# A change to a kernel

A Trainium2 kernel in Tile. Each change is traced through the code before it is run; then its result is given, and at the end why.

## The inputs

From the reference program:

~~~python
D_MODEL = 1024
BATCH = 1
SEQ = 1024
DEPTH = 2
N_MIXERS = 2
N_A_LAYERS = (DEPTH + 1) // 2
N_B_LAYERS = DEPTH // 2
DN_HEADS = 8
DN_HEAD_DIM = 128
DN_KEY = DN_HEADS * DN_HEAD_DIM
DN_VAL = DN_HEADS * DN_HEAD_DIM
DN_QKV = 2 * DN_KEY + DN_VAL
DN_IN = DN_QKV + DN_VAL + 2 * DN_HEADS
DN_CONV = 4
DN_CHUNK = 64
CF_CH = D_MODEL
CF_KERNEL = 31
FF_DIM = 4 * D_MODEL
ALPHA = (2.0 * DEPTH) ** 0.25
BETA_INIT = (8.0 * DEPTH) ** -0.25
N_MOD = 6
LN_EPS = 1e-5
RMS_EPS = 1e-6
L2_EPS = 1e-6
kernel_name = "hybrid_gdn_conformer_deepnorm_adaln"
_drawn_inputs = setup_inputs
def setup_inputs(seed: int = 0) -> dict:
    key = jax.random.key(seed)
    ks = jax.random.split(key, 24)
    nrm = jax.random.normal
    f32 = jnp.float32
    x = nrm(ks[0], (BATCH, SEQ, D_MODEL), f32)
    c = nrm(ks[1], (BATCH, D_MODEL), f32)
    ada_w = nrm(ks[2], (DEPTH, D_MODEL, N_MOD * D_MODEL), f32) * (0.1 * D_MODEL ** -0.5)
    ada_b = nrm(ks[3], (DEPTH, N_MOD * D_MODEL), f32) * 0.01
    ln_g = 1.0 + 0.01 * nrm(ks[4], (DEPTH, 2, D_MODEL), f32)
    ln_b = 0.01 * nrm(ks[5], (DEPTH, 2, D_MODEL), f32)
    dn_w_in = nrm(ks[6], (N_A_LAYERS, D_MODEL, DN_IN), f32) * D_MODEL ** -0.5
    dn_conv_w = nrm(ks[7], (N_A_LAYERS, DN_CONV, DN_QKV), f32) * DN_CONV ** -0.5
    dn_a_log = jnp.log(jax.random.uniform(ks[8], (N_A_LAYERS, DN_HEADS), f32, 1.0, 16.0))
    dt = jnp.exp(jax.random.uniform(ks[9], (N_A_LAYERS, DN_HEADS), f32, float(np.log(1e-3)), float(np.log(1e-1))))
    dn_dt_bias = dt + jnp.log(-jnp.expm1(-dt))
    dn_norm_w = 1.0 + 0.01 * nrm(ks[10], (N_A_LAYERS, DN_HEAD_DIM), f32)
    dn_w_out = nrm(ks[11], (N_A_LAYERS, DN_VAL, D_MODEL), f32) * (BETA_INIT * DN_VAL ** -0.5)
    cf_w_in = nrm(ks[12], (N_B_LAYERS, D_MODEL, 2 * CF_CH), f32) * D_MODEL ** -0.5
    cf_dw_w = nrm(ks[13], (N_B_LAYERS, CF_KERNEL, CF_CH), f32) * CF_KERNEL ** -0.5
    cf_dw_b = 0.01 * nrm(ks[14], (N_B_LAYERS, CF_CH), f32)
    cf_ln_g = 1.0 + 0.01 * nrm(ks[15], (N_B_LAYERS, CF_CH), f32)
    cf_ln_b = 0.01 * nrm(ks[16], (N_B_LAYERS, CF_CH), f32)
    cf_w_out = nrm(ks[17], (N_B_LAYERS, CF_CH, D_MODEL), f32) * (BETA_INIT * CF_CH ** -0.5)
    ff_w1 = nrm(ks[18], (DEPTH, D_MODEL, FF_DIM), f32) * D_MODEL ** -0.5
    ff_w2 = nrm(ks[19], (DEPTH, FF_DIM, D_MODEL), f32) * (BETA_INIT * FF_DIM ** -0.5)
    return {"x": x, "c": c, "ada_w": ada_w, "ada_b": ada_b, "ln_g": ln_g, "ln_b": ln_b,
            "dn_w_in": dn_w_in, "dn_conv_w": dn_conv_w, "dn_a_log": dn_a_log,
            "dn_dt_bias": dn_dt_bias, "dn_norm_w": dn_norm_w, "dn_w_out": dn_w_out,
            "cf_w_in": cf_w_in, "cf_dw_w": cf_dw_w, "cf_dw_b": cf_dw_b, "cf_ln_g": cf_ln_g,
            "cf_ln_b": cf_ln_b, "cf_w_out": cf_w_out, "ff_w1": ff_w1, "ff_w2": ff_w2}
def setup_inputs(seed=0):
    import zlib
    import numpy as np
    out = dict(_drawn_inputs(seed))
    spreads = {}
    factors = {'ada_b': 4.273,
     'ln_g': 2.77,
     'dn_norm_w': 36.327,
     'cf_dw_b': 8.0,
     'cf_ln_g': 64.0,
     'cf_ln_b': 64.0,
     'ln_b': 6.63}
    for name, (base, spread) in spreads.items():
        noise = np.random.default_rng([zlib.crc32(name.encode()), seed]).standard_normal(out[name].shape)
        drawn = base * np.exp(spread * noise) if base else spread * noise
        out[name] = __import__('jax').numpy.asarray(drawn.astype(out[name].dtype))
    for name, factor in factors.items():
        out[name] = (out[name] * factor).astype(out[name].dtype)
    return out
~~~

## The kernel

This version passes the check below.

~~~python
from contextlib import ExitStack
import numpy as np
import concourse.bass as bass
import concourse.tile as tile
from concourse import mybir
from concourse._compat import with_exitstack
F32 = mybir.dt.float32
F32R = mybir.dt.float32r
AF = mybir.ActivationFunctionType
ALU = mybir.AluOpType
PSUM = bass.MemoryType.PSUM
DRAM = bass.MemoryType.DRAM
P = 128
D = 1024
S = 1024
KT = D // P
HALF = 512
NH = 8
NCH = S // P
NC2 = NCH // 2
CONV = 4
CFK = 31
FF = 4096
ALPHA = 4.0 ** 0.25
LN_EPS = 1e-5
RMS_EPS = 1e-6
L2_EPS = 1e-6
NB = 16
SKEW0 = 4
SKEW1 = 5
C_ADAB = 0
C_LNG = C_ADAB + 96
C_LNB = C_LNG + 32
C_CONV = C_LNB + 32
C_NORM = C_CONV + 96
C_DW = C_NORM + 1
C_DWB = C_DW + 8 * CFK
C_CG = C_DWB + 8
C_CB = C_CG + 8
NCOLS = C_CB + 8
K_ID = 0
K_TRI = 1
K_STR = 2
K_LOW = 3
NCONST = 4
CONSTW = NCONST * P + NB * NB + 8
_mark = lambda s: None
@with_exitstack
def tile_hybrid(ctx, tc, xT, c, adaT, cols, rows, gates, w_gate, w_dn, w_dno, w_cf, w_cfo,
                w_1, w_2, consts, out):
    nc = tc.nc
    ve, sc, te, gp = nc.vector, nc.scalar, nc.tensor, nc.gpsimd
    uid = [0]
    def nm(s):
        uid[0] += 1
        return f"{s}_{uid[0]}"
    class Bufs:
        def __init__(self, name, **tags):
            self.stack = ExitStack()
            self.pool, self.tags = self.stack.enter_context(tc.tile_pool(name=name, bufs=1)), tags
        def __call__(self, tag, n=HALF, dt=F32, p=P):
            return self.pool.tile([p, n] if isinstance(n, int) else [p] + n, dt, name=nm(tag), tag=tag,
                                  bufs=self.tags.get(tag, 1))
        def close(self):
            self.stack.close()
    cb = Bufs("const")
    hb = Bufs("act", tz=3, lo=20)
    wb = Bufs("weights", raw=3, whi=2, wlo=2)
    sm = Bufs("small", st=2, mv=2, rs=2, nb=2, ssn=2, nk=2, br2=6, eq=6, gl=6, ss=3, Rt=2, vt=2)
    dr = ctx.enter_context(tc.tile_pool(name="dr", bufs=1, space=DRAM))
    pstack = ExitStack()
    banks = {}
    def psum_phase(**tags):
        pstack.close()
        banks["pool"] = pstack.enter_context(tc.tile_pool(name=nm("psum"), bufs=1, space=PSUM))
        banks.update(tags)
    def bank(tag):
        return banks["pool"].tile([P, HALF], F32, name=nm(tag), tag=tag, bufs=banks[tag])
    psum_phase(pd=2, pp=2, pi0=1, pi1=1, ps=2)
    def blk(j):
        return slice(j * P, (j + 1) * P)
    def half_of(hf):
        return slice(hf * HALF, (hf + 1) * HALF)
    mod = [[cb(f"mod{l}_{j}", KT) for j in range(6)] for l in range(2)]
    condb = cb("condb", D)
    def raw_tile(ap):
        raw = wb("raw", 1024)
        nc.sync.dma_start(raw, ap)
        return raw
    def ada(l, j, k):
        raw = raw_tile(adaT[l, j * KT + k])
        ve.tensor_tensor_reduce(out=raw, in0=raw, in1=condb, op0=ALU.mult, op1=ALU.add,
                                scale=1.0, scalar=0.0, accum_out=mod[l][j][:, k:k + 1])
        a = C_ADAB + l * 48 + j * KT + k
        m = mod[l][j][:, k:k + 1]
        ve.scalar_tensor_tensor(m, m, 1.0 if j in (1, 2, 4, 5) else 0.0, col[:, a:a + 1], op0=ALU.add, op1=ALU.add)
    ada_left = [(0, j, k) for j in (2, 3, 4, 5) for k in range(KT)] + [(1, j, k) for j in range(6) for k in range(KT)]
    def ada_some(n):
        for _ in range(min(n, len(ada_left))):
            ada(*ada_left.pop(0))
    def load_w(ap):
        raw = raw_tile(ap)
        hi = wb("whi", 1024, F32R)
        sc.copy(hi, raw)
        lo = wb("wlo", 1024, F32R)
        ve.tensor_tensor(lo, raw, hi.bitcast(F32), op=ALU.subtract)
        return hi, lo
    def mm3(ps, w, off, acts):
        n = len(acts)
        for i, (ah, al) in enumerate(acts):
            s_ = slice(off + i * P, off + (i + 1) * P)
            te.matmul(ps, lhsT=w[0][:, s_], rhs=ah, start=(i == 0), stop=False)
            te.matmul(ps, lhsT=w[0][:, s_], rhs=al, start=False, stop=False)
            te.matmul(ps, lhsT=w[1][:, s_], rhs=ah, start=False, stop=(i == n - 1))
    H = [[None] * KT, [None] * KT]
    AX = [[None] * KT, [None] * KT]
    def ax_tile(k, hf):
        return hb(f"ax{k}_{hf}")
    def lo_of(lo, x32, hi):
        ve.tensor_tensor(lo, x32, hi.bitcast(F32), op=ALU.subtract)
    def put_h(k, hf, hi_op, x32):
        hi, lo = hb(f"hh{k}_{hf}", dt=F32R), hb("lo", dt=F32R)
        hi_op(hi)
        lo_of(lo, x32, hi)
        H[hf][k] = (hi, lo)
    def power(o, i, e):
        gp.tensor_tensor(o, i, expo[e][:, 0:i.shape[1]], op=ALU.pow)
    def resid(ps, k, hf, g):
        ve.scalar_tensor_tensor(AX[hf][k], ps, g[:, k:k + 1], AX[hf][k], op0=ALU.mult, op1=ALU.add)
    _mark('ada0')
    nc.sync.dma_start(condb, c.broadcast_to([P, D]))
    sc.activation(condb, condb, AF.Silu)
    col = cb("col", NCOLS)
    nc.sync.dma_start(col, cols)
    def h0(k, hf):
        t = hb("tz")
        nc.sync.dma_start(t, xT[k][:, half_of(hf)])
        s_, b_ = mod[0][1][:, k:k + 1], mod[0][0][:, k:k + 1]
        x32 = hb("tz")
        sc.activation(x32, t, AF.Identity, bias=b_, scale=s_)
        put_h(k, hf, lambda hi: sc.activation(hi, t, AF.Identity, bias=b_, scale=s_), x32)
    for k in range(KT):
        ada(0, 0, k)
        ada(0, 1, k)
        h0(k, 0)
    kcl = cb("kcl", CONSTW)
    nc.sync.dma_start(kcl, consts)
    kc = kcl[:, 0:NCONST * P].rearrange("p (n m) -> p n m", m=P)
    low16 = kc[:, K_LOW, :]
    eye = kcl[:, NCONST * P:NCONST * P + NB * NB]
    blk_mask = kcl[:, NCONST * P + NB * NB:]
    gate_c = cb("gate_c", [2, NH])
    nc.sync.dma_start(gate_c, gates.rearrange("(o a) h -> o a h", o=1).broadcast_to([P, 2, NH]))
    ident = kc[:, K_ID, :]
    ones = cb("ones", 1)
    gp.memset(ones, 1.0)
    expo = {}
    for e in (0.5, -0.5):
        expo[e] = cb(nm("expo"), NC2)
        gp.memset(expo[e], e)
    dp = Bufs("dnp")
    db = Bufs("dn", pre=2, k=4, q=4, v=2, NT=2, VT=2, W=2, A=2, X=2, T=1, Xc=2)
    VC = [P, NC2, P]
    GS = [P, NH, NC2]
    nea = dp("nea", NH)
    sc.activation(nea, gate_c[:, 0, :], AF.Exp)
    ve.tensor_scalar(nea, nea, -1.0, None, op0=ALU.mult)
    hist = dp("hist", [24, CONV - 1])
    gp.memset(hist, 0.0)
    states = [dp(f"S{h}", P) for h in range(NH)]
    beta, gam, negam, kdec, gdr = {}, {}, {}, {}, {}
    def v3(t):
        return t.rearrange("p (c m) -> p c m", m=P)
    def bc_col(t2d):
        return t2d.unsqueeze(2).broadcast_to(VC)
    def flat(t):
        return t.rearrange("p h c -> p (h c)")
    def token_gates(hf):
        gw = load_w(w_gate)
        ps = bank("pd")
        mm3(ps, gw, 0, H[hf])
        gt = hb("tz")
        sc.copy(gt[0:16, :], ps[0:16, :])
        gps = bank("pp")
        for j in range(NC2):
            te.transpose(gps[:, j * 16:(j + 1) * 16], gt[0:16, blk(j)], ident[0:16, 0:16])
        gv = gps[:, 0:64].rearrange("p (c t h) -> p t h c", t=2, h=NH)
        def tile_(name):
            return dp(f"{name}{hf}", [NH, NC2])
        b_, gx, gy, gz, gq, gcol = [tile_(n) for n in ("beta", "gx", "gy", "gz", "gq", "gcol")]
        sc.activation(b_, gv[:, 0], AF.Sigmoid)
        ve.tensor_tensor(gx, gv[:, 1], gate_c[:, 1, :].unsqueeze(2).broadcast_to(GS), op=ALU.add)
        ve.tensor_scalar(gy, gx, -1.0, None, op0=ALU.mult)
        ve.tensor_tensor(gy, gx, gy, op=ALU.min)
        sc.activation(gy, gy, AF.Exp)
        ve.tensor_scalar(gz, gy, 2.0, None, op0=ALU.add)
        ve.reciprocal(gz, gz)
        ve.tensor_mul(gy, gy, gz)
        ve.tensor_mul(gz, gy, gy)
        ve.tensor_scalar(gq, gz, 2.0 / 19.0, 2.0 / 17.0, op0=ALU.mult, op1=ALU.add)
        for t_ in range(15, 0, -2):
            ve.tensor_mul(gq, gq, gz)
            ve.tensor_scalar(gq, gq, 2.0 / t_, None, op0=ALU.add)
        ve.tensor_mul(gq, gq, gy)
        ve.scalar_tensor_tensor(gq, gx, 0.0, gq, op0=ALU.max, op1=ALU.add)
        ve.tensor_tensor(gcol, gq, nea.unsqueeze(2).broadcast_to(GS), op=ALU.mult)
        n = NH * NC2
        ps = bank("pp")
        te.matmul(ps[:, 0:n], lhsT=kc[:, K_TRI, :], rhs=flat(gcol), start=True, stop=True)
        te.matmul(ps[:, n:2 * n], lhsT=kc[:, K_STR, :], rhs=flat(gcol), start=True, stop=True)
        gm, ng, kd = [tile_(x) for x in ("gam", "negam", "kdec")]
        ve.tensor_copy(flat(gm), ps[:, 0:n])
        sc.activation(flat(kd), ps[:, n:2 * n], AF.Exp)
        sc.activation(ng, gm, AF.Exp)
        ve.tensor_scalar(ng, ng, -1.0, None, op0=ALU.mult)
        ps = bank("pp")
        te.transpose(ps[0:n, 0:P], flat(gm), ident)
        grow = dp("grow", P, p=n)
        ve.tensor_copy(grow, ps[0:n, 0:P])
        d = dr.tile([NH, HALF], F32, name=nm("gdr"))
        nc.sync.dma_start(d.rearrange("h (c p) -> (h c) p", p=P), grow)
        beta[hf], gam[hf], negam[hf], kdec[hf], gdr[hf] = b_, gm, ng, kd, d
    def conv_tile(nt, hf, tag):
        w = load_w(w_dn[nt])
        ada_some(1)
        ps = bank("pd")
        mm3(ps, w, 0, H[hf])
        pre = db("pre", HALF + CONV - 1)
        gp.tensor_copy(pre[:, 0:CONV - 1], hist[:, nt, :])
        sc.copy(pre[:, CONV - 1:], ps)
        if hf == 0:
            gp.tensor_copy(hist[:, nt, :], pre[:, HALF:])
        a = db(tag)
        b_ = C_CONV + nt * CONV
        sc.activation(a, ps, AF.Copy, scale=col[:, b_ + 3:b_ + 4])
        for j in range(3):
            ve.scalar_tensor_tensor(a, pre[:, j:j + HALF], col[:, b_ + j:b_ + j + 1], a,
                                    op0=ALU.mult, op1=ALU.add)
        sc.activation(a, a, AF.Silu)
        return a
    def head_prep(h, hf, k, q, v):
        ps = bank("pp")
        for i, t in enumerate((k, q)):
            sq = db("sq")
            sc.activation(sq, t, AF.Square)
            for j in range(NC2):
                te.matmul(ps[:, i * NC2 + j:i * NC2 + j + 1], lhsT=sq[:, blk(j)], rhs=ones, start=True, stop=True)
        ssn = sm("ssn", [2, NC2])
        ve.tensor_scalar(flat(ssn), ps[:, 0:2 * NC2], L2_EPS, None, op0=ALU.add)
        nk = sm("nk", NC2)
        power(nk, ssn[:, 0, :], 0.5)
        br2 = sm("br2", NC2)
        ve.reciprocal(br2, ssn[:, 0, :])
        ve.tensor_mul(br2, br2, beta[hf][:, h, :])
        eq = sm("eq", NC2)
        ve.tensor_scalar(eq, ssn[:, 1, :], RMS_EPS * P, None, op0=ALU.mult)
        gb = db("gb")
        nc.sync.dma_start(gb, gdr[hf][h:h + 1, :].broadcast_to([P, HALF]))
        E = hb(f"ax{h % 3}_{1 - hf}")
        ve.tensor_tensor(v3(E), v3(gb), bc_col(gam[hf][:, h, :]), op=ALU.subtract)
        gp.affine_select(v3(E), v3(E), pattern=[[0, NC2], [1, P]], compare_op=ALU.is_ge, fill=-1.0e30,
                         base=0, channel_multiplier=-1)
        sc.activation(E, E, AF.Exp)
        sc.activation(gb, gb, AF.Exp)
        gl = sm("gl", NC2)
        gp.tensor_copy(gl, v3(gb)[:, :, P - 1])
        NT = db("NT")
        g = bank("pp")
        for j in range(NC2):
            te.matmul(g[:, blk(j)], lhsT=k[:, blk(j)], rhs=k[:, blk(j)], start=True, stop=True)
        for j in range(NC2):
            ve.scalar_tensor_tensor(NT[:, blk(j)], g[:, blk(j)], br2[:, j:j + 1], E[:, blk(j)],
                                    op0=ALU.mult, op1=ALU.mult)
        g = bank("pp")
        for j in range(NC2):
            te.matmul(g[:, blk(j)], lhsT=k[:, blk(j)], rhs=q[:, blk(j)], start=True, stop=True)
        ve.tensor_tensor(E, g, E, op=ALU.mult)
        ve.tensor_tensor(q, q, gb, op=ALU.mult)
        kd, vn = hb(f"ax{6 + h % 2}_{1 - hf}"), hb("lo")
        ps = bank("pp")
        for j in range(NC2):
            te.transpose(ps[:, blk(j)], k[:, blk(j)], ident)
        ve.tensor_tensor(v3(kd), v3(ps), bc_col(kdec[hf][:, h, :]), op=ALU.mult)
        ps = bank("pp")
        for j in range(NC2):
            te.transpose(ps[:, blk(j)], v[:, blk(j)], ident)
        ve.tensor_tensor(v3(vn), v3(ps), bc_col(nk), op=ALU.mult)
        return br2, eq, gl, E, kd, vn, NT
    def head_inv(h, hf, NT):
        pi = f"pi{h % 2}"
        d_in = dr.tile([P, HALF], F32, name=nm("d_in"), tag="d_in", bufs=2)
        nc.sync.dma_start(d_in, NT)
        A, X, T = db("A", [NB, NB], p=32), db("X", [NB, NB], p=32), db("T", [NB, NB], p=32)
        for ch in range(NC2):
            diag = bass.AP(d_in.tensor, d_in.offset + ch * P, [[NB * HALF + NB, 8], [HALF, NB], [1, NB]])
            nc.sync.dma_start(A[ch * 8:(ch + 1) * 8], diag)
        gp.tensor_copy(X, eye[0:32].rearrange("p (a b) -> p a b", a=NB))
        for i in range(NB - 1):
            sh = [32, i + 1, NB - 1 - i]
            t = T[:, 0:i + 1, i + 1:]
            ve.tensor_tensor(t, X[:, 0:i + 1, i:i + 1].broadcast_to(sh), A[:, i:i + 1, i + 1:].broadcast_to(sh),
                             op=ALU.mult)
            ve.tensor_tensor(X[:, 0:i + 1, i + 1:], X[:, 0:i + 1, i + 1:], t, op=ALU.subtract)
        d_out = dr.tile([32, NB * NB], F32, name=nm("d_out"), tag="d_out", bufs=2)
        nc.sync.dma_start(d_out, X.rearrange("p a b -> p (a b)"))
        Xc = db("Xc", [NC2, NB])
        nc.sync.dma_start(Xc, bass.AP(d_out.tensor, d_out.offset, [[NB, P], [8 * NB * NB, NC2], [1, NB]]))
        V, VT, W = hb(f"ax{3 + h % 3}_{1 - hf}"), db("VT"), db("W")
        sh = [P, NC2, 8, NB]
        ve.tensor_tensor(V.rearrange("p (c j b) -> p c j b", c=NC2, j=8), Xc.unsqueeze(2).broadcast_to(sh),
                         blk_mask.unsqueeze(1).unsqueeze(3).broadcast_to(sh), op=ALU.mult)
        def transposed(n):
            ps = bank(pi)
            for j in range(NC2):
                te.transpose(ps[0:n, j * n:(j + 1) * n], V[0:n, j * P:j * P + n], ident[0:n, 0:n])
            sc.copy(VT[0:n].rearrange("p (c m) -> p c m", c=NC2)[:, :, 0:n],
                    ps[0:n, 0:NC2 * n].rearrange("p (c m) -> p c m", c=NC2))
        def at(t, j, r, c, n):
            return t[r:r + n, j * P + c:j * P + c + n]
        transposed(P)
        ps = bank(pi)
        for j in range(NC2):
            te.matmul(ps[:, blk(j)], lhsT=NT[:, blk(j)], rhs=VT[:, blk(j)], start=True, stop=True)
        ve.tensor_tensor(v3(W), v3(ps), low16.unsqueeze(1).broadcast_to(VC), op=ALU.mult)
        ps = bank(pi)
        for j in range(NC2):
            te.matmul(ps[:, blk(j)], lhsT=W[:, blk(j)], rhs=V[:, blk(j)], start=True, stop=True)
        ve.tensor_tensor(V, V, ps, op=ALU.subtract)
        for b_, n in ((32, P), (64, 64)):
            transposed(n)
            w = bank(pi)
            for j in range(NC2):
                for r in range(0, P, 2 * b_):
                    te.matmul(at(w, j, r + b_, r, b_), lhsT=at(NT, j, r, r + b_, b_), rhs=at(VT, j, r, r, b_),
                              start=True, stop=True)
            for r in range(0, P, 2 * b_):
                sc.copy(v3(W)[r + b_:r + 2 * b_, :, r:r + b_], v3(w)[r + b_:r + 2 * b_, :, r:r + b_])
            x = bank(pi)
            for j in range(NC2):
                for r in range(0, P, 2 * b_):
                    te.matmul(at(x, j, r, r + b_, b_), lhsT=at(W, j, r + b_, r, b_), rhs=at(V, j, r + b_, r + b_, b_),
                              start=True, stop=True)
            for r in range(0, P, 2 * b_):
                sc.activation(v3(V)[r:r + b_, :, r + b_:r + 2 * b_], v3(x)[r:r + b_, :, r + b_:r + 2 * b_], AF.Copy,
                              scale=-1.0)
        return V
    def head_scan(h, hf, k, q, V, br2, eq, gl, E, kd, vn):
        o_tok = db("o")
        ss = sm("ss", NC2)
        St = states[h]
        for j in range(NC2):
            ch = hf * NC2 + j
            cs = blk(j)
            if ch == 0:
                Rt = vn[:, cs]
            else:
                pp = bank("ps")
                te.matmul(pp[:, 0:P], lhsT=k[:, cs], rhs=St, start=True, stop=True)
                Rt = sm("Rt", P)
                ve.scalar_tensor_tensor(Rt, pp[:, 0:P], negam[hf][:, h, j:j + 1], vn[:, cs], op0=ALU.mult, op1=ALU.add)
            pu = bank("ps")
            te.matmul(pu[:, 0:P], lhsT=V[:, cs], rhs=Rt, start=True, stop=True)
            vt = sm("vt", P)
            ve.tensor_scalar(vt, pu[:, 0:P], br2[:, j:j + 1], None, op0=ALU.mult)
            po = bank("ps")
            if ch:
                te.matmul(po[:, 0:P], lhsT=q[:, cs], rhs=St, start=True, stop=False)
            te.matmul(po[:, 0:P], lhsT=E[:, cs], rhs=vt, start=(ch == 0), stop=True)
            if ch < NCH - 1:
                pS = bank("ps")
                te.matmul(pS[:, 0:P], lhsT=kd[:, cs], rhs=vt, start=True, stop=True)
                if ch == 0:
                    ve.tensor_copy(St, pS[:, 0:P])
                else:
                    ve.scalar_tensor_tensor(St, St, gl[:, j:j + 1], pS[:, 0:P], op0=ALU.mult, op1=ALU.add)
            sc.copy(o_tok[:, cs], po[:, 0:P])
            sc.activation(po[:, 0:P], po[:, 0:P], AF.Square, accum_out=ss[:, j:j + 1])
        ve.scalar_tensor_tensor(ss, ss, 1.0 / P, eq, op0=ALU.mult, op1=ALU.add)
        power(ss, ss, -0.5)
        ve.tensor_tensor(v3(o_tok), v3(o_tok), bc_col(ss), op=ALU.mult)
        ps = bank("ps")
        for j in range(NC2):
            te.transpose(ps[:, blk(j)], o_tok[:, blk(j)], ident)
        AX[hf][h] = ax_tile(h, hf)
        sc.copy(AX[hf][h], ps)
    def head(h, hf):
        _mark(f'proj{hf}{h}')
        k, q, v = conv_tile(8 + h, hf, "k"), conv_tile(h, hf, "q"), conv_tile(16 + h, hf, "v")
        _mark(f'prep{hf}{h}')
        br2, eq, gl, E, kd, vn, NT = head_prep(h, hf, k, q, v)
        _mark(f'inv{hf}{h}')
        V = head_inv(h, hf, NT)
        _mark(f'scan{hf}{h}')
        head_scan(h, hf, k, q, V, br2, eq, gl, E, kd, vn)
    def out_gate(hf):
        for h in range(NH):
            w = load_w(w_dn[24 + h])
            ps = bank("pd")
            mm3(ps, w, 0, H[hf])
            z = hb("tz")
            sc.activation(z, ps, AF.Silu)
            ve.scalar_tensor_tensor(AX[hf][h], z, col[:, C_NORM:C_NORM + 1], AX[hf][h], op0=ALU.mult, op1=ALU.mult)
        for h in range(NH):
            put_h(h, hf, lambda hi: sc.copy(hi, AX[hf][h]), AX[hf][h])
    for hf in range(2):
        _mark(f'gates{hf}')
        token_gates(hf)
        for h in range(NH):
            head(h, hf)
            if hf == 0:
                _mark('h0B')
                h0(h, 1)
        _mark(f'z{hf}')
        out_gate(hf)
    db.close()
    dp.close()
    psum_phase(pd=4, pp=2, ps=2)
    lb = Bufs("ln", tl=2)
    def ln_tok(r, tt):
        st = sm("st", [2, 6])
        pss = []
        for g in range(2):
            ps = bank("pp")
            for j in range(4):
                te.transpose(ps[:, blk(j)], r[g * 4 + j][:, blk(tt)], ident)
            ve.bn_stats(st[:, g, :], ps)
            pss.append(ps)
        mv = sm("mv", 2)
        ve.bn_aggr(mv, st)
        rs = sm("rs", 1)
        gp.tensor_scalar(rs, mv[:, 1:2], LN_EPS, None, op0=ALU.add)
        power(rs, rs, -0.5)
        nb = sm("nb", 1)
        ve.scalar_tensor_tensor(nb, mv[:, 0:1], -1.0, rs, op0=ALU.mult, op1=ALU.mult)
        xn = [hb("lo"), hb("lo")]
        for g in range(2):
            sc.activation(xn[g], pss[g], AF.Identity, bias=nb, scale=rs)
        return xn
    def ln_back(r, evac):
        xs = [ln_tok(r, tt) for tt in range(4)]
        for k in range(KT):
            ps = bank("ps")
            for tt in range(4):
                te.transpose(ps[:, blk(tt)], xs[tt][k // 4][:, blk(k % 4)], ident)
            evac(k, ps)
    def mod_cols(l, which):
        a = (l * 2 + which) * KT
        g, b = col[:, C_LNG + a:C_LNG + a + KT], col[:, C_LNB + a:C_LNB + a + KT]
        shift, scale = (mod[l][3], mod[l][4]) if which == 0 else (mod[l + 1][0], mod[l + 1][1])
        o = cb(f"lnc{l}_{which}", [4, KT])
        ve.tensor_mul(o[:, 0], g, scale)
        ve.tensor_mul(o[:, 1], b, scale)
        ve.tensor_add(o[:, 1], o[:, 1], shift)
        ve.tensor_scalar(o[:, 2], g, ALPHA, None, op0=ALU.mult)
        ve.tensor_scalar(o[:, 3], b, ALPHA, None, op0=ALU.mult)
        return o
    def ln_mod(hf, o):
        r = list(AX[hf])
        def evac(k, ps):
            sg, sb, ag, ab = [o[:, i, k:k + 1] for i in range(4)]
            h32 = lb("tl")
            ve.tensor_scalar(h32, ps, sg, sb, op0=ALU.mult, op1=ALU.add)
            put_h(k, hf, lambda hi: sc.activation(hi, ps, AF.Identity, bias=sb, scale=sg), h32)
            AX[hf][k] = ax_tile(k, hf)
            sc.activation(AX[hf][k], ps, AF.Identity, bias=ab, scale=ag)
        ln_back(r, evac)
    def out_proj(w_dram, g, hf):
        for k in range(KT):
            w = load_w(w_dram[k])
            ps = bank("pd")
            mm3(ps, w, 0, H[hf])
            resid(ps, k, hf, g)
    def mlp_up(mb, l, ci, halves):
        _mark(f'm{l}_up{halves}')
        hid = {hf: [] for hf in halves}
        for f in range(4):
            w = load_w(w_1[l, ci * 4 + f])
            for hf in halves:
                ps = bank("pd")
                mm3(ps, w, 0, H[hf])
                r = hb("tz")
                sc.activation(r, ps, AF.Relu)
                s_ = mb("ts")
                ve.scalar_tensor_tensor(s_, ps, 0.0, r, op0=ALU.max, op1=ALU.mult)
                hi, lo = mb("xh", dt=F32R), mb("xl", dt=F32R)
                sc.copy(hi, s_)
                lo_of(lo, s_, hi)
                hid[hf].append((hi, lo))
        return hid
    def mlp_down(l, ci, hid):
        _mark(f'm{l}_dn{tuple(hid)}')
        for dp_ in range(KT // 2):
            w = load_w(w_2[l, ci, dp_])
            for j in range(2):
                for hf in hid:
                    ps = bank("pd")
                    mm3(ps, w, j * 512, hid[hf])
                    resid(ps, dp_ * 2 + j, hf, mod[l][5])
    def mlp(mb, l, ci, *halves):
        mlp_down(l, ci, mlp_up(mb, l, ci, halves))
    _mark('dno0')
    o00 = mod_cols(0, 0)
    for hf in range(2):
        for k in range(KT):
            AX[hf][k] = ax_tile(k, hf)
            nc.sync.dma_start(AX[hf][k], xT[k][:, half_of(hf)])
            gp.tensor_scalar(AX[hf][k], AX[hf][k], ALPHA, None, op0=ALU.mult)
        _mark(f'dno{hf}')
        out_proj(w_dno, mod[0][2], hf)
        _mark(f'ln00_{hf}')
        ln_mod(hf, o00)
    mb = Bufs("mlp0", xh=8, xl=8, ts=2)
    mlp(mb, 0, 0, 0)
    mlp(mb, 0, 0, 1)
    for ci in range(1, SKEW0):
        mlp(mb, 0, ci, 0, 1)
        _mark('ada1')
        ada_some(100 if ci == SKEW0 - 1 else 16)
    o01, o10 = mod_cols(0, 1), mod_cols(1, 0)
    mb.close()
    mb = Bufs("cf", xh=4, xl=4, ts=2, cv=10, u=5)
    CV = [[None] * KT, [None] * KT]
    chist = cb("chist", [KT, CFK - 1])
    gp.memset(chist, 0.0)
    def cf_in(hf, ct):
        _mark(f'cfin{hf}')
        wv, wg = load_w(w_cf[ct]), load_w(w_cf[KT + ct])
        pv, pg = bank("pd"), bank("pd")
        mm3(pv, wv, 0, H[hf])
        mm3(pg, wg, 0, H[hf])
        sg = hb("tz")
        sc.activation(sg, pg, AF.Sigmoid)
        u = mb("u", HALF + CFK - 1)
        gp.tensor_copy(u[:, 0:CFK - 1], chist[:, ct, :])
        ve.tensor_tensor(u[:, CFK - 1:], pv, sg, op=ALU.mult)
        if hf == 0:
            gp.tensor_copy(chist[:, ct, :], u[:, HALF:])
        _mark(f'conv{hf}')
        at = tc.cur_priority
        tc.cur_priority = at + 4000
        cv = mb("cv")
        b_ = C_DW + ct * CFK
        sc.activation(cv, u[:, CFK - 1:], AF.Identity, bias=col[:, C_DWB + ct:C_DWB + ct + 1],
                      scale=col[:, b_ + CFK - 1:b_ + CFK])
        for j in range(CFK - 1):
            ve.scalar_tensor_tensor(cv, u[:, j:j + HALF], col[:, b_ + j:b_ + j + 1], cv, op0=ALU.mult, op1=ALU.add)
        tc.cur_priority = at
        CV[hf][ct] = cv
    def ln_silu(hf):
        def evac(k, ps):
            s_ = lb("tl")
            sc.activation(s_, ps, AF.Silu, bias=col[:, C_CB + k:C_CB + k + 1], scale=col[:, C_CG + k:C_CG + k + 1])
            put_h(k, hf, lambda hi: sc.copy(hi, s_), s_)
        ln_back(CV[hf], evac)
    def cf_out(hf):
        _mark(f'lncf{hf}')
        ln_silu(hf)
        _mark(f'cfo{hf}')
        out_proj(w_cfo, mod[1][2], hf)
        _mark(f'ln10_{hf}')
        ln_mod(hf, o10)
    def ln01(hf):
        _mark(f'ln01_{hf}')
        ln_mod(hf, o01)
    def pieces(l, ci, hf):
        h_ = {}
        def up():
            h_.update(mlp_up(mb, l, ci, (hf,)))
        return [up, lambda: mlp_down(l, ci, h_)]
    for ci in range(SKEW0, 8):
        mlp(mb, 0, ci, 0)
    ln01(0)
    fill = [p_ for ci in range(SKEW0, 8) for p_ in pieces(0, ci, 1)]
    for p_ in fill[:2]:
        p_()
    fill = fill[2:]
    for ct in range(KT):
        cf_in(0, ct)
        if fill:
            fill.pop(0)()
            if not fill:
                ln01(1)
    fill = [p_ for ci in range(SKEW1) for p_ in pieces(1, ci, 0)]
    for ct in range(3):
        cf_in(1, ct)
    cf_out(0)
    for ct in range(3, 5):
        cf_in(1, ct)
    for ct in range(5, KT):
        fill.pop(0)()
        cf_in(1, ct)
    for p_ in fill[:-2]:
        p_()
    cf_out(1)
    for p_ in fill[-2:]:
        p_()
    for ci in range(SKEW1):
        mlp(mb, 1, ci, 1)
    mb.close()
    mb = Bufs("mlp1", xh=8, xl=8, ts=2)
    for ci in range(SKEW1, 7):
        mlp(mb, 1, ci, 0, 1)
    mlp(mb, 1, 7, 0)
    h7 = mlp_up(mb, 1, 7, (1,))
    mlp_down(1, 7, h7)
    mb.close()
    mb = Bufs("fin")
    rw = [[mb(f"rw{i}{g}") for g in range(2)] for i in range(2)]
    for i in range(2):
        for g in range(2):
            nc.sync.dma_start(rw[i][g], rows[i:i + 1, half_of(g)].broadcast_to([P, HALF]))
    for hf in range(2):
        _mark(f'fin{hf}')
        for tt in range(4):
            xn = ln_tok(AX[hf], tt)
            t0 = (hf * 4 + tt) * P
            for g in range(2):
                ve.tensor_mul(xn[g], xn[g], rw[0][g])
                gp.tensor_tensor(xn[g], xn[g], rw[1][g], op=ALU.add)
                nc.sync.dma_start(out[t0:t0 + P, half_of(g)], xn[g])
    mb.close()
    lb.close()
    pstack.close()
    for b in (sm, wb, hb, cb):
        b.close()
def _wtiles(w):
    k, n = w.shape
    return np.ascontiguousarray(w.reshape(k // P, P, n // P, P).transpose(2, 1, 0, 3)).reshape(n // P, P, k)
def _cols(v):
    return v.reshape(-1, P).T
def _consts():
    i = np.arange(P)
    r, c_ = i[:, None], i[None, :]
    m = [r == c_, r <= c_, r > c_, ((r // NB) % 2 == 1) & (c_ // NB == r // NB - 1),
         np.broadcast_to(np.eye(NB).reshape(1, -1), (P, NB * NB)), r // NB == np.arange(8)[None, :]]
    return np.concatenate([a.astype(np.float32) for a in m], axis=1)
def layout(x, c, ada_w, ada_b, ln_g, ln_b, dn_w_in, dn_conv_w, dn_a_log, dn_dt_bias,
           dn_norm_w, dn_w_out, cf_w_in, cf_dw_w, cf_dw_b, cf_ln_g, cf_ln_b, cf_w_out, ff_w1, ff_w2):
    cols = np.concatenate([
        _cols(ada_b), _cols(ln_g), _cols(ln_b),
        dn_conv_w[0].reshape(CONV, 24, P).transpose(2, 1, 0).reshape(P, 96),
        dn_norm_w[0][:, None],
        cf_dw_w[0].reshape(CFK, KT, P).transpose(2, 1, 0).reshape(P, KT * CFK),
        _cols(cf_dw_b), _cols(cf_ln_g), _cols(cf_ln_b)], axis=1)
    wg = np.zeros((D, P), np.float32)
    wg[:, :16] = dn_w_in[0][:, 4096:4112]
    return {
        "xT": x[0].T.reshape(KT, P, S),
        "c": c,
        "adaT": ada_w.transpose(0, 2, 1).reshape(2, 48, P, D),
        "cols": cols,
        "rows": np.stack([ln_g[1, 1], ln_b[1, 1]]),
        "gates": np.stack([dn_a_log[0], dn_dt_bias[0]]),
        "w_gate": _wtiles(wg)[0],
        "w_dn": _wtiles(dn_w_in[0][:, :4096]),
        "w_dno": _wtiles(dn_w_out[0]),
        "w_cf": _wtiles(cf_w_in[0]),
        "w_cfo": _wtiles(cf_w_out[0]),
        "w_1": np.stack([_wtiles(w) for w in ff_w1]),
        "w_2": ff_w2.reshape(2, 8, 4, P, 4, 2, P).transpose(0, 1, 4, 3, 5, 2, 6).reshape(2, 8, 4, P, 1024),
        "consts": _consts(),
    }
def kernel(**inputs):
    import concourse.bacc as _bacc
    import concourse.tile as _tile
    from concourse.bass_utils import run_bass_kernel_spmd as _run
    nc = _bacc.Bacc("TRN2", target_bir_lowering=False, num_devices=1)
    arrays, args = {}, []
    for name, a in layout(**{k: np.asarray(v) for k, v in inputs.items()}).items():
        a = np.ascontiguousarray(a)
        arrays[f"in_{name}_dram"] = a
        args.append(nc.dram_tensor(f"in_{name}_dram", a.shape, mybir.dt.from_np(a.dtype), kind="ExternalInput").ap())
    args.append(nc.dram_tensor("out_0_dram", (S, D), F32, kind="ExternalOutput").ap())
    with _tile.TileContext(nc) as tc:
        tile_hybrid(tc, *args)
    r = _run(nc, [arrays], core_ids=[0])
    return r.results[0]["out_0_dram"].reshape(1, S, D)
~~~

## The check

Each version is built for the chip and then run in the instruction-level simulator with its race detector on. The run must end, and the outputs must be finite and agree with the reference within bounds. A version can fail by a data race, a semaphore race, a deadlock, NaN or inf, wrong values, a read of memory that it has not written, or a refusal by the build. The simulator fills memory that was never written with NaN and refuses most reads of bytes that still belong to an earlier tile. Tile gives a tile its slot at its first write; tiles of one tag take their slots in the order in which the code first writes them, while other ready work may be reordered; a deadlock over slots is found when the kernel is built. The race detector takes semaphore waits and drains, with what follows from them, as order. Queue order serves between TensorE's matmuls and transposes, except in the row-tile case below; on another engine it does not order a compute instruction's write after an earlier compute instruction's read, whatever the distance. It also counts as data races, when nothing orders them, two engines on one PSUM bank and 32-partition quadrant, reads included; two matmuls from different row tiles of one tiling mode into one bank and quadrant; and two Pool instructions in which different Q7 cores both read or both write the same 16 partitions, the cores being counted from each operand's start partition. A wait on an engine's compute instruction covers its earlier compute instructions. Most reads of SBUF or PSUM bytes last written under another tensor's name are refused, padding included.

## Change 1, to the kernel above

~~~diff
--- before.py
+++ after.py
@@ -26,7 +26,7 @@
 RMS_EPS = 1e-6
 L2_EPS = 1e-6
 NB = 16
-SKEW0 = 4
+SKEW0 = 3
 SKEW1 = 5
 C_ADAB = 0
 C_LNG = C_ADAB + 96
@@ -46,7 +46,7 @@
 CONSTW = NCONST * P + NB * NB + 8
 _mark = lambda s: None
 @with_exitstack
-def tile_hybrid(ctx, tc, xT, c, adaT, cols, rows, gates, w_gate, w_dn, w_dno, w_cf, w_cfo,
+def tile_hybrid(ctx, tc, xT, c, adaT, cols, rows, gates, w_gate, w_first, w_dn, w_dno, w_cf, w_cfo,
                 w_1, w_2, consts, out):
     nc = tc.nc
     ve, sc, te, gp = nc.vector, nc.scalar, nc.tensor, nc.gpsimd
@@ -94,7 +94,8 @@
         a = C_ADAB + l * 48 + j * KT + k
         m = mod[l][j][:, k:k + 1]
         ve.scalar_tensor_tensor(m, m, 1.0 if j in (1, 2, 4, 5) else 0.0, col[:, a:a + 1], op0=ALU.add, op1=ALU.add)
-    ada_left = [(0, j, k) for j in (2, 3, 4, 5) for k in range(KT)] + [(1, j, k) for j in range(6) for k in range(KT)]
+    ada_left = [(l, j, k) for l, j in ((0, 2), (0, 3), (0, 4), (0, 5), (1, 0), (1, 1), (1, 2), (1, 3), (1, 4), (1, 5))
+                for k in range(KT)]
     def ada_some(n):
         for _ in range(min(n, len(ada_left))):
             ada(*ada_left.pop(0))
@@ -105,13 +106,13 @@
         lo = wb("wlo", 1024, F32R)
         ve.tensor_tensor(lo, raw, hi.bitcast(F32), op=ALU.subtract)
         return hi, lo
-    def mm3(ps, w, off, acts):
+    def mm3(ps, w, off, acts, first=True, last=True):
         n = len(acts)
         for i, (ah, al) in enumerate(acts):
             s_ = slice(off + i * P, off + (i + 1) * P)
-            te.matmul(ps, lhsT=w[0][:, s_], rhs=ah, start=(i == 0), stop=False)
+            te.matmul(ps, lhsT=w[0][:, s_], rhs=ah, start=(first and i == 0), stop=False)
             te.matmul(ps, lhsT=w[0][:, s_], rhs=al, start=False, stop=False)
-            te.matmul(ps, lhsT=w[1][:, s_], rhs=ah, start=False, stop=(i == n - 1))
+            te.matmul(ps, lhsT=w[1][:, s_], rhs=ah, start=False, stop=(last and i == n - 1))
     H = [[None] * KT, [None] * KT]
     AX = [[None] * KT, [None] * KT]
     def ax_tile(k, hf):
@@ -139,10 +140,14 @@
         x32 = hb("tz")
         sc.activation(x32, t, AF.Identity, bias=b_, scale=s_)
         put_h(k, hf, lambda hi: sc.activation(hi, t, AF.Identity, bias=b_, scale=s_), x32)
+    first = [bank(t) for t in ("pd", "pd", "pp", "pp", "pi0", "pi1", "ps")]
     for k in range(KT):
         ada(0, 0, k)
         ada(0, 1, k)
         h0(k, 0)
+        w = load_w(w_first[k])
+        for n, ps in enumerate(first):
+            mm3(ps, w, n * P, [H[0][k]], k == 0, k == KT - 1)
     kcl = cb("kcl", CONSTW)
     nc.sync.dma_start(kcl, consts)
     kc = kcl[:, 0:NCONST * P].rearrange("p (n m) -> p n m", m=P)
@@ -176,9 +181,12 @@
     def flat(t):
         return t.rearrange("p h c -> p (h c)")
     def token_gates(hf):
-        gw = load_w(w_gate)
-        ps = bank("pd")
-        mm3(ps, gw, 0, H[hf])
+        if hf == 0:
+            ps = first[0]
+        else:
+            gw = load_w(w_gate)
+            ps = bank("pd")
+            mm3(ps, gw, 0, H[hf])
         gt = hb("tz")
         sc.copy(gt[0:16, :], ps[0:16, :])
         gps = bank("pp")
@@ -221,10 +229,15 @@
         nc.sync.dma_start(d.rearrange("h (c p) -> (h c) p", p=P), grow)
         beta[hf], gam[hf], negam[hf], kdec[hf], gdr[hf] = b_, gm, ng, kd, d
     def conv_tile(nt, hf, tag):
-        w = load_w(w_dn[nt])
-        ada_some(1)
-        ps = bank("pd")
-        mm3(ps, w, 0, H[hf])
+        i = 1 + 3 * (nt % 8) + (1, 0, 2)[nt // 8]
+        if hf == 0 and i < len(first):
+            ps = first[i]
+        else:
+            w = load_w(w_dn[nt])
+            if nt % 2:
+                ada_some(1)
+            ps = bank("pd")
+            mm3(ps, w, 0, H[hf])
         pre = db("pre", HALF + CONV - 1)
         gp.tensor_copy(pre[:, 0:CONV - 1], hist[:, nt, :])
         sc.copy(pre[:, CONV - 1:], ps)
@@ -416,7 +429,7 @@
     dp.close()
     psum_phase(pd=4, pp=2, ps=2)
     lb = Bufs("ln", tl=2)
-    def ln_tok(r, tt):
+    def ln_stats(r, tt):
         st = sm("st", [2, 6])
         pss = []
         for g in range(2):
@@ -432,6 +445,9 @@
         power(rs, rs, -0.5)
         nb = sm("nb", 1)
         ve.scalar_tensor_tensor(nb, mv[:, 0:1], -1.0, rs, op0=ALU.mult, op1=ALU.mult)
+        return mv, rs, nb, pss
+    def ln_tok(r, tt):
+        _, rs, nb, pss = ln_stats(r, tt)
         xn = [hb("lo"), hb("lo")]
         for g in range(2):
             sc.activation(xn[g], pss[g], AF.Identity, bias=nb, scale=rs)
@@ -499,6 +515,7 @@
     def mlp(mb, l, ci, *halves):
         mlp_down(l, ci, mlp_up(mb, l, ci, halves))
     _mark('dno0')
+    ada_some(len(ada_left) - 56)
     o00 = mod_cols(0, 0)
     for hf in range(2):
         for k in range(KT):
@@ -507,6 +524,7 @@
             gp.tensor_scalar(AX[hf][k], AX[hf][k], ALPHA, None, op0=ALU.mult)
         _mark(f'dno{hf}')
         out_proj(w_dno, mod[0][2], hf)
+        ada_some(4)
         _mark(f'ln00_{hf}')
         ln_mod(hf, o00)
     mb = Bufs("mlp0", xh=8, xl=8, ts=2)
@@ -515,8 +533,7 @@
     for ci in range(1, SKEW0):
         mlp(mb, 0, ci, 0, 1)
         _mark('ada1')
-        ada_some(100 if ci == SKEW0 - 1 else 16)
-    o01, o10 = mod_cols(0, 1), mod_cols(1, 0)
+        ada_some(16)
     mb.close()
     mb = Bufs("cf", xh=4, xl=4, ts=2, cv=10, u=5)
     CV = [[None] * KT, [None] * KT]
@@ -547,14 +564,13 @@
         tc.cur_priority = at
         CV[hf][ct] = cv
     def ln_silu(hf):
+        _mark(f'lncf{hf}')
         def evac(k, ps):
             s_ = lb("tl")
             sc.activation(s_, ps, AF.Silu, bias=col[:, C_CB + k:C_CB + k + 1], scale=col[:, C_CG + k:C_CG + k + 1])
             put_h(k, hf, lambda hi: sc.copy(hi, s_), s_)
         ln_back(CV[hf], evac)
     def cf_out(hf):
-        _mark(f'lncf{hf}')
-        ln_silu(hf)
         _mark(f'cfo{hf}')
         out_proj(w_cfo, mod[1][2], hf)
         _mark(f'ln10_{hf}')
@@ -569,31 +585,40 @@
         return [up, lambda: mlp_down(l, ci, h_)]
     for ci in range(SKEW0, 8):
         mlp(mb, 0, ci, 0)
+        _mark('ada1')
+        ada_some(8 if ci < 7 else 100)
+    o01, o10 = mod_cols(0, 1), mod_cols(1, 0)
     ln01(0)
     fill = [p_ for ci in range(SKEW0, 8) for p_ in pieces(0, ci, 1)]
     for p_ in fill[:2]:
         p_()
     fill = fill[2:]
-    for ct in range(KT):
+    for ct in range(6):
         cf_in(0, ct)
-        if fill:
-            fill.pop(0)()
-            if not fill:
-                ln01(1)
+        fill.pop(0)()
+    while fill:
+        fill.pop(0)()
+    ln01(1)
+    cf_in(0, 6)
+    cf_in(0, 7)
+    cf_in(1, 0)
+    ln_silu(0)
+    cf_in(1, 1)
+    cf_in(1, 2)
+    cf_out(0)
+    cf_in(1, 3)
+    cf_in(1, 4)
     fill = [p_ for ci in range(SKEW1) for p_ in pieces(1, ci, 0)]
-    for ct in range(3):
-        cf_in(1, ct)
-    cf_out(0)
-    for ct in range(3, 5):
-        cf_in(1, ct)
     for ct in range(5, KT):
         fill.pop(0)()
         cf_in(1, ct)
-    for p_ in fill[:-2]:
-        p_()
+    while len(fill) > 3:
+        fill.pop(0)()
+    ln_silu(1)
+    fill.pop(0)()
     cf_out(1)
-    for p_ in fill[-2:]:
-        p_()
+    fill.pop(0)()
+    fill.pop(0)()
     for ci in range(SKEW1):
         mlp(mb, 1, ci, 1)
     mb.close()
@@ -601,23 +626,38 @@
     for ci in range(SKEW1, 7):
         mlp(mb, 1, ci, 0, 1)
     mlp(mb, 1, 7, 0)
-    h7 = mlp_up(mb, 1, 7, (1,))
-    mlp_down(1, 7, h7)
-    mb.close()
-    mb = Bufs("fin")
     rw = [[mb(f"rw{i}{g}") for g in range(2)] for i in range(2)]
     for i in range(2):
         for g in range(2):
             nc.sync.dma_start(rw[i][g], rows[i:i + 1, half_of(g)].broadcast_to([P, HALF]))
-    for hf in range(2):
+    def ln_last(hf, tt):
         _mark(f'fin{hf}')
-        for tt in range(4):
-            xn = ln_tok(AX[hf], tt)
-            t0 = (hf * 4 + tt) * P
-            for g in range(2):
-                ve.tensor_mul(xn[g], xn[g], rw[0][g])
-                gp.tensor_tensor(xn[g], xn[g], rw[1][g], op=ALU.add)
-                nc.sync.dma_start(out[t0:t0 + P, half_of(g)], xn[g])
+        mv, rs, nb, pss = ln_stats(AX[hf], tt)
+        t0 = (hf * 4 + tt) * P
+        xn = [hb("lo"), hb("lo")]
+        ve.scalar_tensor_tensor(xn[0], pss[0], mv[:, 0:1], rw[0][0], op0=ALU.subtract, op1=ALU.mult)
+        sc.activation(xn[1], pss[1], AF.Identity, bias=nb, scale=rs)
+        ve.scalar_tensor_tensor(xn[0], xn[0], rs, rw[1][0], op0=ALU.mult, op1=ALU.add)
+        gp.tensor_tensor(xn[1], xn[1], rw[0][1], op=ALU.mult)
+        gp.tensor_tensor(xn[1], xn[1], rw[1][1], op=ALU.add)
+        for g in range(2):
+            nc.sync.dma_start(out[t0:t0 + P, half_of(g)], xn[g])
+    hid = mlp_up(mb, 1, 7, (1,))
+    for tt in range(4):
+        ln_last(0, tt)
+    for q in range(2):
+        qs = slice(q * 256, (q + 1) * 256)
+        _mark('m1_last')
+        for dp_ in range(KT // 2):
+            w = load_w(w_2[1, 7, dp_])
+            for j in range(2):
+                ps = bank("pd")
+                k = dp_ * 2 + j
+                mm3(ps[:, 0:256], w, j * 512, [(a[:, qs], b[:, qs]) for a, b in hid[1]])
+                ve.scalar_tensor_tensor(AX[1][k][:, qs], ps[:, 0:256], mod[1][5][:, k:k + 1], AX[1][k][:, qs],
+                                        op0=ALU.mult, op1=ALU.add)
+        for tt in range(2 * q, 2 * q + 2):
+            ln_last(1, tt)
     mb.close()
     lb.close()
     pstack.close()
@@ -652,6 +692,8 @@
         "rows": np.stack([ln_g[1, 1], ln_b[1, 1]]),
         "gates": np.stack([dn_a_log[0], dn_dt_bias[0]]),
         "w_gate": _wtiles(wg)[0],
+        "w_first": np.concatenate([wg] + [dn_w_in[0][:, n * P:(n + 1) * P] for n in (8, 0, 16, 9, 1, 17, 10)],
+                                  axis=1).reshape(KT, P, 1024),
         "w_dn": _wtiles(dn_w_in[0][:, :4096]),
         "w_dno": _wtiles(dn_w_out[0]),
         "w_cf": _wtiles(cf_w_in[0]),
~~~

### Trace

1. The hunks, in order.
   - `SKEW0` goes from 4 to 3; the signature gains `w_first`; `ada_left` is rewritten.
   - `mm3` gains `first`/`last`.
   - The prologue takes seven PSUM tiles and accumulates into them.
   - `token_gates` and `conv_tile` read those tiles when `hf == 0`, and `ada_some(1)` runs only for odd `nt`.
   - `ln_tok` is split into `ln_stats` plus a rest.
   - `ada_some` calls move, and `o01, o10` move after the half-0 MLP.
   - `ln_silu` leaves `cf_out`, and the cf order changes.
   - The `rw` tiles move into `mlp1`; `ln_last` and a quarter-split last down-projection are added; `layout` gains `w_first`.

2. `ada_left`: ten pairs times 8 gives 80 entries in the old order. `ada` reads no new memory. The order is unchanged; only the calls matter (step 6).

3. `w_first` data. `wg` plus seven 128-column blocks gives [1024, 1024], reshaped to (8, 128, 1024), so `w_first[k][p, n*128+m]` is weight row k*128+p, block n. `mm3(ps, w, n * P, [H[0][k]], k == 0, k == KT - 1)` has one act, so it takes columns n*128 to n*128+127 as lhsT: K rows k, block n. Trip k=0 starts the group, k=4 adds, k=7 stops. Each group owns a whole bank, so one group's start flag cannot clear another's bits (the Trainium skill's PSUM page: a first matmul clears the bits of its bank in the quadrants written). Block 7 (`nt` 10) goes unused. The `layout` key order w_gate, w_first, w_dn matches the signature.

4. Index map `i = 1 + 3 * (nt % 8) + (1, 0, 2)[nt // 8]`: nt 8→1, 0→2, 16→3, 9→4, 1→5, 17→6, 10→7. The blocks were built as 8, 0, 16, 9, 1, 17, so each match is right, and 7 fails `i < len(first)`. Block 0 is the gate, read through `first[0]` rows 0:16. The parameter `first` of `mm3` shadows only inside `mm3`.

5. Does holding seven banks deadlock the slots? Slots: pd = gate, k0; pp = q0, v0; pi0 = k1; pi1 = q1; ps = v1, one ps free.
   - `gps = bank("pp")` in `token_gates(0)` needs a pp slot, whose holders are read later in the code by `conv_tile(0)` and `conv_tile(16)`. Those readers are `sc.copy(pre[:, CONV - 1:], ps)` and `sc.activation(a, ps, ...)`. They need `hist`, `pre`, `col` and a q or v slot, none of which comes from the gates. They are ready work and may go ahead of the blocked transpose.
   - `pre` has 2 slots, in order k0, q0, v0, k1, q1, v1; each is freed by its own convolution's Vector ops.
   - `head_inv(0)` needs pi0, held by k1, which is read in head 1's `conv_tile(9)`. That uses k slot 2 of 4 and nothing from head 0's inversion. pi1 is likewise freed by q1.
   - `head_scan(0)` takes the free ps slot; v1 takes the second of two `v` slots, v0 having the first.
   - `gt` takes a `tz` slot and waits on `gps`; the later `h0(0, 1)` tiles come after it in order, and no first convolution needs `tz`.
   
   No cycle forms.

6. Is every modulation column written before its reader? Odd `nt` with a fresh load: half 0 has 12 − 3 (9, 1, 17) = 9, half 1 has 12, so 21 in all and 59 remain. `ada_some(len(ada_left) - 56)` does 3, so 24 are done: (0,2), (0,3), (0,4). `mod_cols(0, 0)` reads `mod[0][3]` and `mod[0][4]`, and `out_proj` reads `mod[0][2]`: present. Two `ada_some(4)` calls finish (0,5) before the first `mlp`. Then ci = 1, 2 take 32 of 48, and ci = 3, 4 take the last 16. `o01, o10` follow and read layer 1 columns 0, 1, 3, 4. All precede.

7. MLP coverage with `SKEW0` 3. Half 0: ci 0; 1, 2; 3–7; then `ln01(0)`. Half 1: ci 0; 1, 2; then ten pieces for 3–7: 2 at once, 6 in the loop, 2 in the `while`, then `ln01(1)`, before `cf_in(1, 0)`. Up and down alternate, so xh=4 holds one set. Layer 1 half 0: ten pieces, 3 popped, 4 popped, then 1, then 2. ci 5–6 run for both halves and 7 separately. Complete.

8. Does early `ln_silu` destroy H? `ln_silu(0)` rewrites `H[0]` after `cf_in(0, 7)`, its last old reader; `cf_in(1, 1)` reads `H[1]`. `ln_silu(1)` rewrites `H[1]` after `cf_in(1, 7)`; the piece between reads `H[0]`. `cf_out` then consumes the right one.

9. Slots there. `cv=10`: eight for half 0, then (1,0), (1,1); (1,2) is the eleventh and needs a `CV[0]` tile, read by `ln_silu(0)`, which precedes it and depends only on half 0. `lo=20`: the other half 8 + `xn` 8 + four new = 20; after k=3 the four `xs[tt][0]` are free, so k=4 proceeds. This peak is the same as in `ln_mod` before. It fits.

10. SBUF: `rw` adds 4 × 2 KiB to `mlp1`: 18 × 2 + 8 = 44 KiB. The `cf` pool at the same place holds 10 × 2 + 10 × 2 + 5 × 2168 B, about 50.6 KiB, so the peak does not move. `rw` is written by DMA before `ln_last` reads it.

11. `ln_last`: `(pss[0] - mean) * g`, then `* rs + b`: the layer norm. The first op has one PSUM input, legal on VectorE. The other half normalises on ScalarE, then Pool multiplies and adds in SBUF only. All operands start at partition 0. `mv`, `rs` and `nb` are held in two slots each and freed in turn.

12. Quarter split: `qs` for q=0 is columns 0:256, q=1 is 256:512. `ln_last(1, tt)` for tt = 0, 1 reads `blk(tt)` within 0:256, and 2, 3 within 256:512. `mm3` uses lhsT offset j*512 with four acts; `w` is reloaded each q. `ps[:, 0:256]` is fully written before its read. `AX[0]` is final before `ln_last(0, tt)`. `hid[1]` keeps four of eight xh slots.

13. Forecast: no fault follows from the printed lines. The riskiest new access is the `gps` transpose waiting on pp banks read later in code; it closes because `sc.copy(pre[:, CONV - 1:], ps)` depends on nothing from the gates. The version should pass, with some doubt left over the scheduler's slot handling.

Verdict before the run: it passes the check (chance of passing: 86 in 100).

### Result

The version passed the check.

## Why change 1 passed

A near version read memory that it had not written, or went out of bounds:

~~~text
RuntimeError: Attempt to read data for sbuf tensor mod0_4_6_76 (id: 10) accessed memory that's partially uninitialized
~~~

From that version to this one:

~~~diff
--- before.py
+++ after.py
@@ -516,4 +516,5 @@
         mlp_down(l, ci, mlp_up(mb, l, ci, halves))
     _mark('dno0')
+    ada_some(len(ada_left) - 56)
     o00 = mod_cols(0, 0)
     for hf in range(2):
@@ -524,4 +525,5 @@
         _mark(f'dno{hf}')
         out_proj(w_dno, mod[0][2], hf)
+        ada_some(4)
         _mark(f'ln00_{hf}')
         ln_mod(hf, o00)
~~~

The place where it could most easily have broken is the supply of modulation columns. `ada_left` holds 80 entries, and `conv_tile` now calls `ada_some(1)` only on a fresh load with odd `nt`. Half 0 gives 12 − 3 = 9 calls, since 9, 1 and 17 are preloaded; half 1 gives 12. So 21 entries are done: all of (0, 2), all of (0, 3) and k = 0 to 4 of (0, 4).

`mod_cols(0, 0)` then reads all eight columns of `mod[0][4]` in `ve.tensor_mul(o[:, 0], g, scale)`. In the near version columns 5, 6 and 7 were not yet written at that read (their `ada` calls would have come only with a later `ada_some`), which fits the message's "mod0_4" and "partially uninitialized".

`ada_some(len(ada_left) - 56)` computes 59 − 56 = 3, exactly those columns. The two `ada_some(4)` calls then write the eight columns of `mod[0][5]` before the first `mlp_down` uses them; that line missing alone is not run.

In the kernel before the change, all 48 `conv_tile` calls ran `ada_some(1)`, covering the 32 layer-0 entries and 16 more.

The rule, that a VectorE read of unwritten SBUF is refused, comes from the check and the message; the counts come from the code.

The trace in hindsight. The forecast was right, and step 6 decided it: its 9 + 12 = 21, 59 left and 3 more recount correctly, and it places every column before its reader. Step 8 is false in "the piece between reads `H[0]`". After three pops and four more, the next of the ten alternating pieces is index 7, a `mlp_down`, which reads the hidden tiles and updates `AX[0]`; the conclusion stands. Step 13 names the `gps` transpose as the riskiest access, while the near version broke at the columns closed in step 6. The pass settles the slot doubt of steps 5 and 13 for the build and simulator; it settles nothing about the chip.

To carry over. When a change thins out calls that drain a work list as a side effect, recount how many entries are done before each reader, and check that the added calls make up the difference.
